# A change to a kernel

A Trainium2 kernel in raw Bass. Each change is traced through the code before it is run; then its result is given, and at the end why.

## The inputs

From the reference program:

~~~python
D_MODEL = 1024
BATCH = 1
SEQ = 256
DEPTH = 2
GRID_W = 64
CTX_LEN = 256
N_MIXERS = 3
CHUNK = 64
EPS = 1e-6
ALPHA = (2 * DEPTH) ** 0.25
BETA = (8 * DEPTH) ** -0.25
M_INNER = 2 * D_MODEL
M_HEADS = 4
M_DV = M_INNER // M_HEADS
M_DQK = M_DV // 2
M_CONV = 3
A_HEADS = 8
A_QLORA = 384
A_KVLORA = 256
A_DNOPE = 128
A_DROPE = 64
A_DV = 128
ROPE_BASE = 10000.0
Q_BLOCK = 128
G_HEADS = 4
G_DK = D_MODEL // (2 * G_HEADS)
G_DV = D_MODEL // G_HEADS
G_RANK = 16
G_TAU = 16.0
FFN_DIM = 2816
FFN_CONV = 3
D_MIX = D_MODEL
N_MIXERS_2 = 4
GROUP_W = D_MIX // N_MIXERS_2
N_PARTS = 10
D_IN = N_PARTS * GROUP_W
CONV_A_K = 31
DIFF_HEADS = 4
DIFF_DQK = GROUP_W // (2 * DIFF_HEADS)
DIFF_DV = 2 * DIFF_DQK
ROPE_HALF = DIFF_DQK // 2
CHUNK_2 = 128
SG_GROUPS = 4
SG_DIM = GROUP_W // SG_GROUPS
CONV_D_K = 3
D_FF = 4 * D_MODEL
_drawn_inputs = setup_inputs
def setup_inputs(seed=0):
    out = dict(first_inputs(seed))
    for name, value in second_inputs(seed + 1).items():
        if name != "x":
            out[name + "_2"] = value
    return out
def setup_inputs(seed=0):
    import zlib
    import numpy as np
    out = dict(_drawn_inputs(seed))
    spreads = {}
    factors = {'ada_b': 3.916,
     'ffn_conv_b': 8.0,
     'm_conv_b': 6.625,
     'm_norm_g': 8.0,
     'a_w_dq': 8.0,
     'a_q_norm': 8.0,
     'a_w_uq': 8.0,
     'a_w_dkv': 4.399,
     'a_kv_norm': 8.0,
     'a_w_ukv': 3.143,
     'a_w_out': 4.073,
     'conv_a_b_2': 8.0,
     'ln_a_g_2': 7.239,
     'ln_a_b_2': 64.0,
     'lam_q1_2': 3.938,
     'lam_k1_2': 5.672,
     'lam_q2_2': 8.0,
     'lam_k2_2': 8.0,
     'subln_g_2': 7.194,
     'sg_ln_g_2': 7.737,
     'sg_ln_b_2': 64.0,
     'sg_b_2': 7.562,
     'norm2_g_2': 3.477}
    for name, (base, spread) in spreads.items():
        noise = np.random.default_rng([zlib.crc32(name.encode()), seed]).standard_normal(out[name].shape)
        drawn = base * np.exp(spread * noise) if base else spread * noise
        out[name] = jnp.asarray(drawn.astype(out[name].dtype))
    for name, factor in factors.items():
        out[name] = (out[name] * factor).astype(out[name].dtype)
    return out
~~~

## The kernel

This version passes the check below. Parts that the changes do not touch are left out, as marked.

~~~python
import math
from contextlib import ExitStack
import numpy as np
import concourse.bass as bass
from concourse import mybir
F32 = mybir.dt.float32
F32R = mybir.dt.float32r
ALU = mybir.AluOpType
ACT = mybir.ActivationFunctionType
AX_X = mybir.AxisListType.X
P = 128
D = 1024
DT = D // P
CTX = 256
T = 512
LAT = slice(CTX, T)
EPS = 1e-6
# ... lines 18 to 31 left out
ADA_PACE = {"og": (1, 1), "up": (0, 1), "v": (1, 1), "qk": (1, 1), "mo": (1, 1), "f1": (0, 1), "z0": (0, 1), "z1": (0, 1),
# ... lines 33 to 35 left out
def rng(full):
    return slice(0, T) if full else LAT
# ... lines 38 to 40 left out
    def __init__(self, name, source, k_tiles, groups, full=True, token_major=False, freed_by="act", row0=0,
                 kc=None):
        self.name, self.source, self.k_tiles, self.groups = name, source, k_tiles, groups
        self.full, self.token_major, self.freed_by, self.row0 = full, token_major, freed_by, row0
        self.width = len(groups[0])
# ... lines 46 to 51 left out
def plan():
# ... lines 53 to 80 left out
        full = l == 0
# ... lines 82 to 106 left out
    for u, (ph, g, c, _, _) in enumerate(units):
        count, every = ADA_PACE.get(ph.name, ADA_PACE.get(ph.name[:2], (1, 2)))
# ... lines 109 to 126 left out
nsq_after = list(np.cumsum([8, 8, 2, 3, 8, 8] + [8, 2, 2, 1, 1, 8] * 2 + [8]).tolist())
# ... lines 128 to 147 left out
def two_stacks(nc, A):
    with ExitStack() as ctx:
# ... lines 150 to 152 left out
        def sem(name):
            if name not in sems:
                sems[name] = ctx.enter_context(nc.semaphore(name))
            return sems[name]
# ... lines 157 to 163 left out
        ones = sb("ones", [P, P])
        ident = sb("ident", [P, P])
# ... lines 166 to 168 left out
        small = sb("small", [P, 64])
# ... lines 170 to 174 left out
        TMP = xv[:, 8 * T:16 * T].rearrange("p (t n) -> p t n", n=T)
        V = xv[:, :].rearrange("p (s e) -> p s e", e=4 * T)
        MEAN, RSTD = TMP[:, 6], TMP[:, 7]
# ... lines 178 to 190 left out
        WD = wgt[:, 0:3072].rearrange("p (d n) -> p d n", d=2)
# ... lines 192 to 247 left out
        PS = ctx.enter_context(nc.psum_tensor("PS", [P, 8, T], F32))
# ... lines 249 to 251 left out
        def SQ(n):
            return TMP[:, 4 + n % 2]
# ... lines 254 to 256 left out
        def _(sp):
# ... lines 258 to 264 left out
            sp.dma_start(crow[:].rearrange("p v k -> p (v k)"), A["crow"][0:1, :].broadcast_to([P, 2 * D])).then_inc(sem("crow_in0"), 16)
# ... lines 266 to 279 left out
        def _(pool):
# ... lines 281 to 317 left out
            pool.dma_start(crow[:].rearrange("p v k -> p (v k)"), A["crow"][1:2, :].broadcast_to([P, 2 * D])).then_inc(sem("crow_in1"), 16)
# ... lines 319 to 327 left out
            for l in range(2):
# ... lines 329 to 331 left out
                for g in range(4):
                    pool.dma_start(sgb[64 * (g % 2):64 * (g % 2) + 64, g // 2, :],
                                   A["sgb"][l, g:g + 1, :].broadcast_to([64, P])).then_inc(sem("mix_in"), 16)
            pool.wait_ge(sem("final"), 8)
# ... lines 336 to 342 stand in the diff
                    for k in range(8):
                        at = m * UNIT + k * P
                        mm = pe.matmul(PS[:, 7, 2 * m:2 * m + 2], xv[:, at:at + P], cond[:, 0, k, :],
                                       start=(k == 0), stop=(k == 7))
                    if m % 2:
                        mm.then_inc(sem("ada_sum"), 1)
                pe.wait_ge(sem("first_scale"), 16)
                for m in range(8, 16):
                    for v in range(2):
                        at = v * UNIT + (m - 8) * P
                        mm = pe.matmul(PS[:, 7, 2 * m + v:2 * m + v + 1], first_acc[:, at:at + P], ones[:, 0:1],
                                       start=True, stop=True)
                    if m % 2:
                        mm.then_inc(sem("ada_sum"), 1)
            def linear(name, hi, lo, ready=(), each=None, behind=None, between=None):
                ph = LIN[name]
                for what, value in ready:
                    pe.wait_ge(sem(what), value)
                r = rng(ph.full)
                for g in range(len(ph.groups)):
                    for c, ks in enumerate(ph.chunks):
                        u = ph.u0 + g * ph.nch + c
                        s = w_slot(u)
                        pe.wait_ge(sem("w_split"), u + 1)
                        for m in range(ph.tpg):
                            t = ph.t0 + g * ph.tpg + m
                            if c == 0 and t >= BANKS:
                                freed, n = TILES[t - BANKS]
                                pe.wait_ge(sem(f"free_{freed}"), n)
                            for kk, k in enumerate(ks):
                                if each and g == 0 and m == 0:
                                    pe.wait_ge(sem(each[0]), each[1] + k + 1)
                                if ph.token_major:
                                    at = slice(kk * ph.width, (kk + 1) * ph.width)
                                    pairs = [(hi(k)[:, m * P:(m + 1) * P], w_hi[:, s, at]),
                                             (hi(k)[:, m * P:(m + 1) * P], w_lo[:, s, at]),
                                             (lo(k)[:, m * P:(m + 1) * P], w_hi[:, s, at])]
                                    out = PS[:, t % BANKS, 0:ph.width]
                                else:
                                    at = slice(kk * ph.width + m * P, kk * ph.width + (m + 1) * P)
                                    pairs = [(w_hi[:, s, at], hi(k)), (w_hi[:, s, at], lo(k)), (w_lo[:, s, at], hi(k))]
                                    out = PS[:, t % BANKS, r]
                                for i, (a, b) in enumerate(pairs):
                                    mm = pe.matmul(out, a, b, start=(k == 0 and i == 0),
                                                   stop=(k == ph.k_tiles - 1 and i == 2))
                            if c == ph.nch - 1:
                                mm.then_inc(sem("tile_done"), 1)
                            elif m == ph.tpg - 1:
                                mm.then_inc(sem("unit_used"), 1)
                        if between:
                            between(g, c)
                    if behind:
                        behind(g)
            def sum_squares(n, bank, cols, lhs, width):
                for i in range(n):
                    if i == 0:
                        if ncall[0] > 0:
                            pe.wait_ge(sem("var"), ncall[0])
                        ncall[0] += 1
                    nsq[0] += 1
# ... lines 403 to 422 stand in the diff
            mx = (lambda k: m_hi[:, k, :], lambda k: m_lo[:, k, :])
            heads = (hs_hi, lambda k: m_lo[:, k, :])
            hx = lambda full: (lambda k: h_hi[:, k, rng(full)], lambda k: h_lo[:, k, rng(full)])
            hid = lambda full: (lambda k: hid_hi[:, k, rng(full)], lambda k: hid_lo[:, k, rng(full)])
            linear("up", *h0, each=("h_lo", 0))
            linear("v", *mx, each=("up_lo", 0))
            def gate_products():
                pe.wait_ge(sem("gate_wlo"), 1)
                for k in range(16):
                    w = slice(k * 16, (k + 1) * 16)
                    for i, (a, b) in enumerate(((gate_hi, m_hi), (gate_hi, m_lo), (gate_lo, m_hi))):
                        mm = pe.matmul(PS[0:16, 4, :], a[:, w], b[:, k, :], start=(k == 0 and i == 0), stop=(k == 15 and i == 2))
                mm.then_inc(sem("gate_mm"), 1)
# ... lines 436 to 441 left out
            def gate_columns():
                pe.wait_ge(sem("gate_m"), 1)
                pe.wait_ge(sem("gate_pre"), 4)
                for i in range(4):
                    for b in range(4):
                        at = 16 * i + 4 * b
                        mm = pe.transpose(PS[:, 4, at:at + 4], gates[:, 2 + i, b * P:(b + 1) * P], ident[0:4, 0:4])
                mm.then_inc(sem("gcol_t"), 1)
# ... lines 450 to 457 left out
            def gate_tile(h, b):
                ph, n = LIN["og"], 4 * h + b
                for c in range(4):
# ... lines 461 to 467 left out
                    for kk in range(2):
                        k, at = 2 * c + kk, slice(kk * T, (kk + 1) * T)
                        tok = slice(b * P, (b + 1) * P)
                        for i, (x, w) in enumerate(((m_hi[:, k, tok], w_hi), (m_hi[:, k, tok], w_lo), (m_hi[:, 8 + k, tok], w_hi))):
                            mm = pe.matmul(PS[:, 6 + n % 2, :], x, w[:, w_slot(u), at],
                                           start=(k == 0 and i == 0), stop=(k == 7 and i == 2))
                    if c < 3 and b == 3:
                        mm.then_inc(sem("unit_used"), 1)
                mm.then_inc(sem("tile_done"), 1)
            def head_scores(h):
# ... lines 478 to 480 left out
                for b in range(4):
                    if h:
                        pe.wait_ge(sem("pv_used"), 4 * h - 4 + (1, 1, 2, 3)[b])
                    bank, cols = score_span(b)
                    for kk in range(2):
                        mm = pe.matmul(PS[:, bank, cols], qk[:, 2 * h + kk, b * P:(b + 1) * P],
                                       qk[:, 8 + 2 * h + kk, 0:CTX if b < 2 else T], start=(kk == 0), stop=(kk == 1))
                    mm.then_inc(sem("scores"), 1)
            def turn_weights(h):
                for b in range(4):
# ... lines 491 to 495 left out
                    for s in range(2 if b < 2 else 4):
                        bank, at = ((4, 5, 3, 3)[s], b * P if s < 2 else (s - 2) * CTX + (b - 2) * P)
                        mm = pe.transpose(PS[:, bank, at:at + P], WD[:, 0, lo + s * P:lo + (s + 1) * P], ident[:])
                mm.then_inc(sem("wt_t"), 1)
            def head_values(h):
                pe.wait_ge(sem("wt"), 3 * (h + 1))
                for b in range(4):
                    n = 2 if b < 2 else 4
                    for s in range(n):
                        at = s * T + b * P if s < 2 else 2 * T + (s - 2) * CTX + (b - 2) * P
                        mm = pe.matmul(PS[:, b, :], WD[:, 1, :][:, at:at + P], V[:, s, h * T:(h + 1) * T],
                                       start=(s == 0), stop=(s == n - 1))
                    mm.then_inc(sem("pv"), 1)
            def turn_heads(h, banks):
# ... lines 510 to 512 left out
                for e in range(4):
                    if e == 3 and h < NH - 1:
                        pe.wait_ge(sem("wraw"), 8 * (h + 2))
                    for b in range(4):
                        mm = pe.transpose(PS[:, banks[e], b * P:(b + 1) * P], gated(h, b)[:, e * P:(e + 1) * P], ident[:])
                    mm.then_inc(sem("hs_t"), 1)
# ... lines 519 to 534 left out
            residual_product("mout", *heads, True, True, ready=[("pv_used", 14)], each=("hs_lo", 0), between=behind_mout)
            def feed_forward(tag, full, n_h):
                mean, n = tag[0] == "f", 11 if tag[0] == "f" else 16
                linear(f"{tag}in0", *hx(full), each=("h_lo", 8 * n_h))
                linear(f"{tag}out0", *hid(full), each=("hid_lo", hid0[tag]))
                linear(f"{tag}in1", *hx(full))
                residual_product(f"{tag}out1", *hid(full), full, mean, each=("hid_lo", hid0[tag] + n))
            feed_forward("f0", True, 1)
# ... lines 543 to 553 stand in the diff
            pe.wait_ge(sem("free_act"), LIN["uqr"].free0 + LIN["uqr"].n_tiles)
            pe.wait_ge(sem("arope_in"), 32)
            for i in range(5):
                src = kr[:, LAT] if i == 4 else qr[:, i, :]
# ... lines 558 to 568 left out
            def mla_values(h):
# ... lines 570 to 572 left out
                for s in range(4):
                    mm = pe.matmul(PS[:, 2 + h % 2, 0:CTX], vm[:, s, h * P:(h + 1) * P],
                                   TMP[:, 2 + s // 2, (s % 2) * CTX:(s % 2 + 1) * CTX], start=(s == 0), stop=(s == 3))
                mm.then_inc(sem("att_o"), 1)
            mla_scores(0)
            for i in range(16):
# ... lines 579 to 583 left out
                for s in range(4):
                    mm = pe.matmul(PS[:, 4 + i % 2, s * P:(s + 1) * P], TMP[:, i % 2, s * P:(s + 1) * P], scale_of(i, 0),
                                   start=True, stop=True)
                mm.then_inc(sem("att_t"), 1)
# ... lines 588 to 590 left out
            residual_product("aout", *hl, False, True, ready=[("o_lo", 8)])
            feed_forward("f1", False, 3)
            item = [16]
# ... lines 594 to 600 stand in the diff
                toks = range(4) if full else range(2, 4)
                def sum_two(first, what):
                    for j in range(2):
                        pe.wait_ge(sem(what), 2 * l + j + 1)
                        mm = pe.matmul(PS[:, 4, r], ones[:], first(j), start=(j == 0), stop=(j == 1))
                    mm.then_inc(sem("xsum"), 1)
                def spatial_gate(g):
                    if g == 3:
                        sum_two(lambda j: z[:, 12 + j, r], "sv_in")
                        pe.wait_ge(sem("lam_prod"), l + 1)
                        pe.matmul(PS[:, 6, 0:2], ones[0:32, :], small[0:32, 48:50], start=True, stop=True)\
                            .then_inc(sem("lam_mm"), 1)
                    if g == 5:
                        sum_squares(2, 5, r, ones[:], n)
                    if g == 6:
                        pe.wait_ge(sem("sv_done"), 2 * (l + 1))
                        pe.wait_ge(sem("lam_exp"), l + 1)
                        for s in toks:
                            for j in range(2):
                                at = (s % 2) * CTX + j * P
                                mm = pe.transpose(PS[:, (6, 4)[s // 2], at:at + P], z[:, 12 + j, s * P:(s + 1) * P], ident[:])
                        mm.then_inc(sem("st_t"), 1)
                    if g == 7:
                        pe.wait_ge(sem("mix_in"), 112 * (l + 1))
                        pe.wait_ge(sem("stok"), l + 1)
                        for j in range(2):
                            for s in toks:
                                for gi in range(2):
                                    c = 2 * j + gi
                                    mm = pe.matmul(PS[64 * gi:64 * gi + 64, 5 + j, s * P:(s + 1) * P],
                                                   stok[:, s, c * 64:(c + 1) * 64], sgw[:, c, :], start=True, stop=True)
                            mm.then_inc(sem("sg_mm"), 1)
# ... lines 633 to 637 left out
                for s in range(4):
                    for j in range(2):
                        mm = pe.transpose(PS[:, 2 + s // 2, (s % 2) * CTX + j * P:(s % 2) * CTX + (j + 1) * P],
                                          z[:, 8 + j, s * P:(s + 1) * P], ident[:])
                    if s % 2:
                        mm.then_inc(sem("vt"), 1)
# ... lines 644 to 648 left out
                pe.wait_ge(sem("var"), ncall[0])
                items = [(h, s) for h in range(4) for s in toks]
                base = item[0]
                def scores(i):
# ... lines 653 to 655 left out
                    for j in range(2):
                        b = 64 * (h % 2) + 32 * j
                        mm = pe.matmul(PS[:, 2 * (i % 2) + j, 0:nk], z[b:b + 32, 4 + h // 2, s * P:(s + 1) * P],
                                       z[b:b + 32, 6 + h // 2, 0:nk], start=True, stop=True)
                    mm.then_inc(sem("att_s"), 1)
                def values(h):
# ... lines 662 to 664 left out
                    for c, nks in ([(slice(0, CTX), 2)] if full else []) + [(LAT, 4)]:
                        for ks in range(nks):
                            mm = pe.matmul(PS[64 * (h % 2):64 * (h % 2) + 64, 6, c], vtok[:, ks, h * 64:(h + 1) * 64],
                                           probs_t[:, ks, c], start=(ks == 0), stop=(ks == nks - 1))
                    mm.then_inc(sem("att_o"), 1)
                scores(0)
                for i, (h, s) in enumerate(items):
# ... lines 672 to 675 left out
                    for ks in range(2 if s < 2 else 4):
                        for j in range(2):
                            mm = pe.matmul(PS[:, 4 + i % 2, ks * P:(ks + 1) * P], probs[:, i % 2, j, ks * P:(ks + 1) * P],
                                           scale_of(i, j), start=(j == 0), stop=(j == 1))
                    mm.then_inc(sem("att_t"), 1)
# ... lines 681 to 684 left out
                for j in range(2):
                    sum_squares(1, 5, r, drot[:, 1, :], n)
                residual_product(f"wo{l}", *hx(full), full, False, ready=[("y_lo", 8 * (l + 1))])
# ... lines 688 to 694 stand in the diff
                    s, w = w_slot(u), A["units_width"][u]
                    act.wait_ge(sem(f"raw_in{s}"), 16 * (u // RING + 1))
                    if u >= RING:
                        act.wait_ge(sem(UNITS[u - RING][3]), UNITS[u - RING][4])
                    act.activation(w_hi[:, s, 0:w], raw[:, s, 0:w], ACT.Copy).then_inc(sem("w_hi"), 1)
                    nsplit[0] += 1
# ... lines 701 to 706 left out
            def only_split(name):
                split_to(LIN[name].u0 + len(LIN[name].groups) * LIN[name].nch + LEAD)
            def square(ap, width):
                if nsq[0] >= 2:
# ... lines 711 to 716 stand in the diff
                act.activation(ap, ap, ACT.Sqrt).then_inc(sem("sd"), 1)
            act.wait_ge(sem("consts_in"), 96)
            act.activation(cond[:].rearrange("p a b c -> p (a b c)"), cond[:].rearrange("p a b c -> p (a b c)"),
# ... lines 720 to 792 left out
            def head_squares(h):
# ... lines 794 to 799 left out
                act.activation(hrs, hrs, ACT.Sqrt).then_inc(sem("hsd"), 1)
# ... lines 801 to 837 left out
            only_split("mout")
            def ln_squares(full, n):
                r = rng(full)
# ... lines 841 to 847 stand in the diff
                for t in range(8):
                    act.wait_ge(sem("xn"), 8 * n + t + 1)
                    act.activation(X[:, t, r], X[:, t, r], ACT.Identity, bias=vec1[:, V1["ln_b"] + col + t:V1["ln_b"] + col + t + 1])\
                        .then_inc(sem("xb"), 1)
                    if n_h is not None and t:
                        hi_tile(n_h, t - 1, full)
                if n_h is not None:
                    hi_tile(n_h, 7, full)
            def hi_tile(n, t, full):
                r = rng(full)
                act.wait_ge(sem("h_made"), 8 * n + t + 1)
                act.activation(h_hi[:, t, r], TMP[:, t % 4, r], ACT.Copy).then_inc(sem("h_hi"), 1)
            def conv_ffn(tag, full):
                r = rng(full)
# ... lines 862 to 895 left out
            def copy_to(aps, full=True):
                def evacuate(i, t):
                    act.wait_ge(sem("tile_done"), t + 1)
                    act.activation(aps(i), PS[:, t % BANKS, rng(full)], ACT.Copy).then_inc(sem("free_act"), 1)
# ... lines 900 to 904 left out
            def c_hi(i):
                act.wait_ge(sem("c_made"), i + 1)
# ... lines 907 to 921 stand in the diff
            phase("uqn", copy_to(lambda i: qn[:, i, :], False))
            phase("uqr", copy_to(lambda i: qr[:, i, :], False))
# ... lines 924 to 930 left out
            def o_hi(h):
                act.wait_ge(sem("att_o"), h + 1)
                act.activation(h_hi[:, h, LAT], PS[:, 2 + h % 2, 0:CTX], ACT.Copy).then_inc(sem("o_hi"), 1)
            only_split("uqr")
            for i in range(16):
                act.wait_ge(sem("att_nb"), i + 1)
                c = 8 * (i % 2)
                act.activation(TMP[:, i % 2, :], PS[:, i % 2, :], ACT.Exp, bias=small[:, 8 + c:9 + c], scale=MLA_SCALE,
                               accum_out=small[:, 9 + c:10 + c]).then_inc(sem("att_e"), 1)
# ... lines 940 to 945 left out
            only_split("aout")
# ... lines 947 to 949 left out
            def squares_behind(name, full):
                ph, r = LIN[name], rng(full)
                for g in range(5):
                    split_to(ph.u0 + min(g + 1, 4) * ph.nch + LEAD)
                    for t in (2 * g - 2, 2 * g - 1) if g else ():
                        act.wait_ge(sem("free_dve"), ph.free0 + t + 1)
# ... lines 956 to 962 stand in the diff
                        ins = act.activation(h_hi[:, t, c], TMP[:, t % 4, c], ACT.Identity,
                                             bias=mod[:, par, 8 * chunk + t, v:v + 1])
                    ins.then_inc(sem("h_hi"), 1)
            ny, item = [0], [16]
            for l in range(2):
                full = l == 0
                r, n = rng(full), (T if full else CTX)
# ... lines 970 to 978 left out
                def z_tile(i, t):
# ... lines 980 to 992 left out
                    if i == 10:
                        act.wait_ge(sem("lam_mm"), l + 1)
                        act.activation(small[:, 50:52], PS[:, 6, 0:2], ACT.Exp).then_inc(sem("lam_exp"), 1)
# ... lines 996 to 1051 left out
                for i, (h, s) in enumerate(items):
# ... lines 1053 to 1055 left out
                    for j in range(2):
                        ins = act.activation(probs[:, i % 2, j, 0:nk], PS[:, 2 * (i % 2) + j, 0:nk], ACT.Exp,
                                             bias=small[:, c + j:c + j + 1], scale=DIFF_SCALE,
                                             accum_out=small[:, c + 2 + j:c + 3 + j])
# ... lines 1060 to 1067 left out
                for j in range(2):
                    act.wait_ge(sem("ot"), 2 * l + j + 1)
                    square(TMP[:, j, r], n)
                    root(RSTD[:, r])
                for j in (2, 3):
                    y_hi(j)
# ... lines 1074 to 1084 stand in the diff
                    s, w = w_slot(u), A["units_width"][u]
                    dve.wait_ge(sem("w_hi"), u + 1)
                    dve.tensor_tensor(w_lo[:, s, 0:w], raw[:, s, 0:w], w_hi[:, s, 0:w].bitcast(F32), ALU.subtract)\
                        .then_inc(sem("w_split"), 1)
                    nsplit[0] += 1
# ... lines 1090 to 1104 left out
            def chained():
                chain[0] += 1
                return chain[0]
            def phase(name, evacuate):
                ph = LIN[name]
                for g in range(len(ph.groups)):
                    split_to(ph.u0 + (g + 1) * ph.nch + LEAD)
                    for m in range(ph.tpg):
# ... lines 1113 to 1118 stand in the diff
                    nmean[0] += 1
                    dve.wait_ge(sem("xsum"), nmean[0])
                else:
                    dve.wait_ge(sem("sq_used"), nsq_after[nvar[0] - 1])
                dve.tensor_scalar(dst, PS[:, bank, cols], 1.0 / count, EPS, ALU.mult, ALU.add).then_inc(sem("var"), 1)
                dve.wait_ge(sem("sd"), nvar[0])
                dve.reciprocal(dst, dst).then_inc(sem("dve_chain"), 1)
                dve.wait_ge(sem("dve_chain"), chained())
            def mean(count, cols):
                nmean[0] += 1
                dve.wait_ge(sem("xsum"), nmean[0])
                dve.tensor_scalar(MEAN[:, cols], PS[:, 4, cols], 1.0 / count, None, ALU.mult).then_inc(sem("dve_chain"), 1)
                dve.wait_ge(sem("dve_chain"), chained())
            def modulation(layer, lo, hi, nv=2, gains=()):
# ... lines 1133 to 1142 left out
                dve.tensor_tensor(mod[:, par, lo:hi, 0:nv], sums, bias, ALU.add).then_inc(sem("mod_read"), 1)
                nmod[0] += 1
                dve.wait_ge(sem("mod_read"), nmod[0])
                for chunk in (1, 4):
                    if lo <= 8 * chunk < hi:
                        scale = mod[:, par, 8 * chunk:8 * chunk + 8, 0:nv]
                        dve.tensor_scalar(scale, scale, 1.0, None, ALU.add).then_inc(sem("dve_chain"), 1)
                        dve.wait_ge(sem("dve_chain"), chained())
                        if gains:
                            g = gains[chunk // 3]
                            gain = vec2[:, g:g + 8].rearrange("p (m v) -> p m v", v=1).broadcast_to([P, 8, nv])
                            dve.tensor_tensor(scale, scale, gain, ALU.mult).then_inc(sem("dve_chain"), 1)
                            dve.wait_ge(sem("dve_chain"), chained())
# ... lines 1156 to 1189 left out
                    dve.tensor_scalar(dst, src, taps[1], bias, ALU.mult, ALU.add).then_inc(sem("dve_chain"), 1)
                    dve.wait_ge(sem("dve_chain"), chained())
                else:
                    dve.tensor_scalar(dst, src, taps[1], None, ALU.mult).then_inc(sem("dve_chain"), 1)
                    dve.wait_ge(sem("dve_chain"), chained())
                dve.scalar_tensor_tensor(out=d[:, :, 1:], in0=s[:, :, 0:CTX - 1], scalar=taps[0], in1=d[:, :, 1:],
                                         op0=ALU.mult, op1=ALU.add).then_inc(sem("dve_chain"), 1)
                dve.wait_ge(sem("dve_chain"), chained())
# ... lines 1198 to 1202 left out
                    ins.then_inc(sem("dve_chain"), 1)
                    dve.wait_ge(sem("dve_chain"), chained())
# ... lines 1205 to 1237 left out
                dve.tensor_scalar(gates[:, 4:6, :], gates[:, 2:4, :], -1.0, None, ALU.mult).then_inc(sem("dve_chain"), 1)
                dve.wait_ge(sem("dve_chain"), chained())
# ... lines 1240 to 1242 left out
                dve.tensor_scalar(gates[:, 2:4, :], gates[:, 2:4, :], 0.0, None, ALU.min).then_inc(sem("dve_chain"), 1)
                dve.wait_ge(sem("dve_chain"), chained())
                dve.tensor_tensor(gates[:, 2:4, :], gates[:, 2:4, :], gates[:, 4:6, :], ALU.subtract)\
                    .then_inc(sem("dve_chain"), 1)
                dve.wait_ge(sem("dve_chain"), chained())
# ... lines 1248 to 1250 left out
                        dve.tensor_tensor_scan(d, s, s, 0.0, op, ALU.bypass).then_inc(sem("dve_chain"), 1)
                        dve.wait_ge(sem("dve_chain"), chained())
                        return
                    dve.tensor_tensor_scan(d[:, 0:CTX][:, ::-1], s[:, 0:CTX][:, ::-1], s[:, 0:CTX][:, ::-1], 0.0, op, ALU.bypass)\
                        .then_inc(sem("dve_chain"), 1)
                    dve.wait_ge(sem("dve_chain"), chained())
                    dve.tensor_tensor_scan(d[:, LAT][:, ::-1], s[:, LAT][:, ::-1], s[:, LAT][:, ::-1], d[:, 0:1], op, ALU.bypass)\
                        .then_inc(sem("dve_chain"), 1)
                    dve.wait_ge(sem("dve_chain"), chained())
# ... lines 1260 to 1284 left out
            def head_weights(h):
                for i in range(8):
# ... lines 1287 to 1289 left out
                    bank, cols = score_span(b)
# ... lines 1291 to 1298 left out
                    .then_inc(sem("dve_chain"), 1)
                dve.wait_ge(sem("dve_chain"), chained())
                dve.tensor_tensor(den, den, floor[:, :, :, h], ALU.max).then_inc(sem("dve_chain"), 1)
                dve.wait_ge(sem("dve_chain"), chained())
                dve.reciprocal(inv, den).then_inc(sem("inv"), 1)
                dve.wait_ge(sem("inv"), h + 1)
                for b in range(4):
# ... lines 1306 to 1308 left out
                    dve.scalar_tensor_tensor(out=WD[:, 0, lo + first:hi], in0=WD[:, 1, lo + first:hi], scalar=inv[:, 1, b:b + 1],
                                             in1=WD[:, 0, lo + first:hi], op0=ALU.mult, op1=ALU.add).then_inc(sem("wsum"), 1)
            def head_gated(h):
# ... lines 1312 to 1316 left out
                dve.tensor_scalar(hrs, hsq, 1.0 / T, EPS, ALU.mult, ALU.add).then_inc(sem("hvar"), 1)
                dve.wait_ge(sem("hsd"), h + 1)
                dve.reciprocal(hrs, hrs).then_inc(sem("hrs"), 1)
# ... lines 1320 to 1331 left out
            dve.tensor_scalar(X[:, :, :], X[:, :, :], ALPHA, None, ALU.mult).then_inc(sem("dve_chain"), 1)
            dve.wait_ge(sem("dve_chain"), chained())
            nacc = [0]
            def residual(name, full, par, chunk, adds=None):
                r = rng(full)
                sq0 = nsq_after[nvar[0]] - 8
                def add_tile(i):
                    dve.wait_ge(sem("free_dve"), LIN[name].free0 + i + 1)
                    if i > 1:
                        dve.wait_ge(sem("tiles_added"), nacc[0])
                    first = X[:, 0, r] if i == 1 else MEAN[:, r]
                    dve.tensor_tensor(MEAN[:, r], first, X[:, i, r], ALU.add).then_inc(sem("tiles_added"), 1)
                    nacc[0] += 1
                def add_square(i):
                    dve.wait_ge(sem("sq_made"), sq0 + i + 1)
                    if i > 1:
                        dve.wait_ge(sem("sq_used"), sq0 + i)
                    n = r.stop - r.start
                    first = SQ(sq0)[:, 0:n] if i == 1 else RSTD[:, r]
                    dve.tensor_tensor(RSTD[:, r], first, SQ(sq0 + i)[:, 0:n], ALU.add)\
                        .then_inc(sem("sq_used"), 2 if i == 1 else 1)
# ... lines 1353 to 1369 left out
            def h_lo_tile(n, t, full):
                r = rng(full)
# ... lines 1372 to 1374 left out
            def layer_norm(n, full, gcol_at, n_h):
                r = rng(full)
# ... lines 1377 to 1386 stand in the diff
                    h_lo_tile(n_h, 6, full)
                    h_lo_tile(n_h, 7, full)
            def conv_ffn(tag, layer, full):
                r = rng(full)
                dve.wait_ge(sem("h_made"), 16 if full else 32)
                dve.tensor_scalar(X[:, :, r], X[:, :, r], ALPHA, None, ALU.mult).then_inc(sem("dve_chain"), 1)
                dve.wait_ge(sem("dve_chain"), chained())
# ... lines 1394 to 1425 left out
            layer_norm(1, True, 8, 2)
            dve.tensor_scalar(X[:, :, LAT], X[:, :, LAT], ALPHA, None, ALU.mult).then_inc(sem("dve_chain"), 1)
# ... lines 1428 to 1434 stand in the diff
                j = i if i < 2 else i - 2
# ... lines 1436 to 1450 stand in the diff
                only_split(name)
            def rotate(i, n, n0, ap, table, bank):
# ... lines 1453 to 1455 left out
                dve.tensor_tensor(ap, ap, table[:, 0, :], ALU.mult).then_inc(sem("dve_chain"), 1)
                dve.wait_ge(sem("dve_chain"), chained())
                dve.tensor_tensor(ap, ap, tmp, ALU.add).then_inc(sem("roped"), 1)
            for i in range(5):
                rotate(i, 5, 0, kr[:, LAT] if i == 4 else qr[:, i, :], arope, 4)
            dve.wait_ge(sem("roped"), 5)
            def mla_probs(i):
                c = 8 * (i % 2)
                dve.wait_ge(sem("att_e"), i + 1)
                dve.reciprocal(small[:, 11 + c:12 + c], small[:, 9 + c:10 + c]).then_inc(sem("dve_chain"), 1)
                dve.wait_ge(sem("dve_chain"), chained())
# ... lines 1467 to 1472 left out
            for i in range(16):
                c = 8 * (i % 2)
                dve.wait_ge(sem("att_s"), i + 1)
                dve.tensor_reduce(small[:, 10 + c:11 + c], PS[:, i % 2, :], AX_X, ALU.max).then_inc(sem("dve_chain"), 1)
                dve.wait_ge(sem("dve_chain"), chained())
                dve.tensor_scalar(small[:, 8 + c:9 + c], small[:, 10 + c:11 + c], -MLA_SCALE, None, ALU.mult)\
# ... lines 1479 to 1486 left out
            dve.wait_ge(sem("vec2_in"), 16)
            modulation(2, 0, 48, gains=(V2["norm1_g_2"], V2["norm2_g_2"]))
# ... lines 1489 to 1495 stand in the diff
                        ins = dve.scalar_tensor_tensor(out=h_lo[:, t, c], in0=TMP[:, t % 4, c], scalar=scalar(par, chunk, t, v),
                                                       in1=h_hi[:, t, c].bitcast(F32), op0=ALU.add, op1=ALU.subtract)
                    ins.then_inc(sem("h_lo"), 1)
                for t in range(8):
                    if t >= 4:
# ... lines 1501 to 1507 stand in the diff
                lo(7)
            def mlp(tag, full, par):
                r = rng(full)
# ... lines 1511 to 1528 left out
            for l in range(2):
# ... lines 1530 to 1541 left out
                def gated_linear_unit():
                    dve.memset(glu[:].rearrange("p j s n -> p (j s n)"), 0.0).then_inc(sem("dve_chain"), 1)
                    dve.wait_ge(sem("dve_chain"), chained())
# ... lines 1545 to 1548 left out
                    ins.then_inc(sem("dve_chain"), 1)
                    dve.wait_ge(sem("dve_chain"), chained())
# ... lines 1551 to 1576 left out
                            .then_inc(sem("dve_chain"), 1)
                        dve.wait_ge(sem("dve_chain"), chained())
                        dve.tensor_scalar(small[:, 53:54], small[:, 52:53], -lam_init, None, ALU.add).then_inc(sem("lam"), 1)
                        dve.tensor_scalar(small[:, 54:55], col(vec2, V2["subln_g_2"] + l), 1.0 - lam_init, None, ALU.mult)\
                            .then_inc(sem("dve_chain"), 1)
                        dve.wait_ge(sem("dve_chain"), chained())
# ... lines 1583 to 1610 left out
                for j in range(2):
# ... lines 1612 to 1615 left out
                    dve.tensor_tensor(out.rearrange("p (c q) -> p c q", q=P), PS[:, 5 + j, r].rearrange("p (c q) -> p c q", q=P),
                                      bias, ALU.add).then_inc(sem("sg_used"), 1)
# ... lines 1618 to 1620 left out
                for j in range(2):
                    dve.tensor_tensor(conv[:, j, r], conv[:, j, r], RSTD[:, r], ALU.mult).then_inc(sem("conv_n"), 1)
# ... lines 1623 to 1625 left out
                def short_conv(j):
                    out = y_slot()
                    dve.tensor_tensor(z[:, 16 + j, r], z[:, 16 + j, r], z[:, 18 + j, r], ALU.mult)\
                        .then_inc(sem("dve_chain"), 1)
                    dve.wait_ge(sem("dve_chain"), chained())
# ... lines 1631 to 1641 left out
                def probabilities(i):
# ... lines 1643 to 1645 left out
                    dve.reciprocal(small[:, c + 6:c + 8], small[:, c + 2:c + 4]).then_inc(sem("dve_chain"), 1)
                    dve.wait_ge(sem("dve_chain"), chained())
                    dve.tensor_tensor(small[:, c + 7:c + 8], small[:, c + 7:c + 8], small[:, 53:54], ALU.mult)\
                        .then_inc(sem("dve_chain"), 1)
                    dve.wait_ge(sem("dve_chain"), chained())
# ... lines 1651 to 1656 left out
                for i, (h, s) in enumerate(items):
# ... lines 1658 to 1661 left out
                    ins.then_inc(sem("dve_chain"), 1)
                    dve.wait_ge(sem("dve_chain"), chained())
                    dve.tensor_scalar(small[:, c:c + 2], small[:, c + 4:c + 6], -DIFF_SCALE, None, ALU.mult).then_inc(sem("att_nb"), 1)
# ... lines 1665 to 1672 left out
                for j in range(2):
                    rstd(5, 64, r, RSTD[:, r])
                    out = y_slot()
                    dve.scalar_tensor_tensor(out=out, in0=TMP[:, j, r], scalar=small[:, 54:55], in1=RSTD[:, r],
                                             op0=ALU.mult, op1=ALU.mult).then_inc(sem("y_made"), 1)
                    dve.wait_ge(sem("y_made"), 6 * l + 5 + j)
                for j in range(2):
                    y_lo(2 + j, 8 * l + 7 + j)
# ... lines 1681 to 1690 stand in the diff
    return np.ascontiguousarray(np.concatenate([arrays[name].reshape(-1, P) for name, _ in spec]).T)
def rope_tables(blocks, freqs):
    n = len(freqs)
# ... lines 1694 to 1766 left out
~~~

## The check

Each version is built for the chip and then run in the instruction-level simulator with its race detector on. The run must end, and the outputs must be finite and agree with the reference within bounds. A version can fail by a data race, a semaphore race, a deadlock, NaN or inf, wrong values, a read of memory that it has not written, or a refusal by the build. The simulator fills memory that was never written with NaN and refuses most reads of bytes that still belong to an earlier tile.

## Change 1, to the kernel above

~~~diff
--- before.py
+++ after.py
@@ -336,7 +336,7 @@
             pool.dma_start(A["out"], X[:, :, LAT]).then_inc(sem("out_done"), 16)
         @block.tensor
         def _(pe):
-            nsq, ncall, nacc = [0], [0], [0]
+            nsq, ncall, nacc, nspread = [0], [0], [0], [0]
             def first_modulation():
                 for m in range(8):
                     pe.wait_ge(sem(f"ada0_in{m // 2}"), 16)
@@ -403,20 +403,38 @@
                     pe.wait_ge(sem("sq_made"), nsq[0])
                     pe.matmul(PS[:, bank, cols], lhs, SQ(nsq[0] - 1)[:, 0:width], start=(i == 0), stop=(i == n - 1))\
                         .then_inc(sem("sq_used"), 1)
+            def token_squares(n, width):
+                if ncall[0] > 0:
+                    pe.wait_ge(sem("var"), ncall[0])
+                ncall[0] += 1
+                for i in range(n):
+                    nsq[0] += 1
+                    pe.wait_ge(sem("sq_made"), nsq[0])
+                    for j in range(width // P):
+                        mm = pe.matmul(PS[:, 5, j:j + 1], SQ(nsq[0] - 1)[:, j * P:(j + 1) * P], ones[:, 0:1],
+                                       start=(i == 0 and j == 0), stop=(i == n - 1 and j == width // P - 1))
+                    mm.then_inc(sem("sq_used"), 1)
+            def spread(cols, width):
+                nspread[0] += 1
+                pe.wait_ge(sem("diag"), nspread[0])
+                pe.matmul(PS[:, 7, cols], ones[:], RSTD[:, 0:width], start=True, stop=True).then_inc(sem("spread"), 1)
             def residual_product(name, hi, lo, full, mean, **more):
-                r = rng(full)
+                r, width = rng(full), T if full else CTX
                 linear(name, hi, lo, **more)
                 if mean:
                     nacc[0] += 7
                     pe.wait_ge(sem("tiles_added"), nacc[0])
                     pe.matmul(PS[:, 4, r], ones[:], MEAN[:, r], start=True, stop=True).then_inc(sem("xsum"), 1)
-                    sum_squares(8, 5, r, ones[:], T if full else CTX)
+                    token_squares(8, width)
                 else:
                     pe.wait_ge(sem("var"), ncall[0])
                     ncall[0] += 1
                     nsq[0] += 8
                     pe.wait_ge(sem("sq_used"), nsq[0])
-                    pe.matmul(PS[:, 5, r], ones[:], RSTD[:, r], start=True, stop=True).then_inc(sem("xsum"), 1)
+                    for j in range(width // P):
+                        mm = pe.matmul(PS[:, 5, j:j + 1], RSTD[:, r][:, j * P:(j + 1) * P], ones[:, 0:1], start=True, stop=True)
+                    mm.then_inc(sem("xsum"), 1)
+                spread(r, width)
             pe.wait_ge(sem("cond"), 1)
             first_modulation()
             h0 = (lambda k: h0_hi[:, k, :], lambda k: h0_lo[:, k, :])
@@ -543,11 +561,11 @@
             hl = (lambda k: h_hi[:, k, LAT], lambda k: h_lo[:, k, LAT])
             linear("dkv", *hx(True), each=("h_lo", 16))
             linear("dkr", *hx(True))
-            sum_squares(2, 5, slice(0, T), ones[:], T)
-            linear("dq", *hl)
+            token_squares(2, T)
+            linear("dq", *hl, behind=lambda g: spread(slice(0, T), T) if g == 0 else None)
             ckv_x = (lambda k: ckv_hi[:, k, :], lambda k: ckv_lo[:, k, :])
-            sum_squares(3, 5, slice(0, CTX), ones[:], CTX)
-            linear("ukn", *ckv_x, ready=[("c_lo", 2)])
+            token_squares(3, CTX)
+            linear("ukn", *ckv_x, ready=[("c_lo", 2)], behind=lambda g: spread(slice(0, CTX), CTX) if g == 0 else None)
             linear("ukv", *ckv_x)
             linear("uqn", lambda k: cq_hi[:, k, :], lambda k: cq_lo[:, k, :], ready=[("c_lo", 5)])
             linear("uqr", lambda k: cq_hi[:, k, :], lambda k: cq_lo[:, k, :])
@@ -594,7 +612,8 @@
             for l in range(2):
                 full = l == 0
                 if l == 0:
-                    sum_squares(8, 5, slice(0, T), ones[:], T)
+                    token_squares(8, T)
+                    spread(slice(0, T), T)
                 linear(f"kv{l}", *hx(True), each=("h_lo", 8 * (4 + 2 * l)))
                 r, n = rng(full), (T if full else CTX)
                 z0 = LIN[f"z{l}"].free0
@@ -688,7 +707,7 @@
                 feed_forward(f"g{l}", full, 5 + 2 * l)
         @block.scalar
         def _(act):
-            nsplit, nsq, nsd, chain = [0], [0], [0], [0]
+            nsplit, nsq, nsd, nwarm = [0], [0], [0], [0]
             def split_to(n):
                 while nsplit[0] < min(n, len(UNITS)):
                     u = nsplit[0]
@@ -711,6 +730,13 @@
                     act.wait_ge(sem("sq_used"), nsq[0] - 1)
                 act.activation(SQ(nsq[0])[:, 0:width], ap, ACT.Square).then_inc(sem("sq_made"), 1)
                 nsq[0] += 1
+            def warm_root():
+                nwarm[0] += 1
+                if nwarm[0] > 1:
+                    act.wait_ge(sem("warm"), nwarm[0] - 1)
+                act.activation(small[:, 36:37], ones[:, 0:1], ACT.Sqrt).then_inc(sem("warm"), 1)
+            def root_columns(n):
+                root(small[:, 24:24 + n])
             def root(ap):
                 nsd[0] += 1
                 act.wait_ge(sem("var"), nsd[0])
@@ -841,7 +867,8 @@
                 for t in range(8):
                     act.wait_ge(sem("xc"), 8 * n + t + 1)
                     square(X[:, t, r], T if full else CTX)
-                root(RSTD[:, r])
+                warm_root()
+                root_columns(4 if full else 2)
             def layer_norm(n, full, col, n_h):
                 ln_squares(full, n)
                 r = rng(full)
@@ -907,15 +934,16 @@
                 dst, src = (ckv_hi[:, i, :], ckv[:, i, :]) if i < 2 else (cq_hi[:, i - 2, :], cq[:, i - 2, :])
                 act.activation(dst, src, ACT.Copy).then_inc(sem("c_hi"), 1)
             phase("dkr", copy_to(lambda i: kr[:, :]))
-            root(RSTD)
+            warm_root()
+            root_columns(4)
             c_hi(0)
             c_hi(1)
             phase("dq", copy_to(lambda i: cq[:, i, :], False))
             for t in range(3):
                 act.wait_ge(sem("free_act"), LIN["dq"].free0 + t + 1)
                 square(cq[:, t, :], CTX)
+            root_columns(2)
             phase("ukn", copy_to(lambda i: kn[:, i, :]))
-            root(MEAN[:, 0:CTX])
             for i in (2, 3, 4):
                 c_hi(i)
             phase("ukv", copy_to(lambda i: vm[:, i % 4, (i // 4) * T:(i // 4 + 1) * T]))
@@ -956,7 +984,8 @@
                         square(X[:, t, r], T if full else CTX)
             def rms(n_h, full, chunk, par):
                 r = rng(full)
-                root(RSTD[:, r])
+                warm_root()
+                root_columns(4 if full else 2)
                 for t in range(8):
                     act.wait_ge(sem("h_made"), 8 * n_h + t + 1)
                     for i, (c, v) in enumerate(halves(full)):
@@ -1074,11 +1103,13 @@
                 squares_behind(f"wo{l}", full)
                 rms(5 + 2 * l, full, 3, l)
                 mlp(f"g{l}", full)
-            root(RSTD[:, LAT])
+            warm_root()
+            root_columns(2)
         @block.vector
         def _(dve):
             nstep = [0]
             nsplit, nvar, chain, nmean, ny, natt, nmod = [0], [0], [0], [0], [0], [0], [0]
+            nspread = [0]
             def split_to(n):
                 while nsplit[0] < min(n, len(UNITS)):
                     u = nsplit[0]
@@ -1113,6 +1144,25 @@
                         evacuate(g * ph.tpg + m, ph.t0 + g * ph.tpg + m)
             def only_split(name):
                 split_to(LIN[name].u0 + len(LIN[name].groups) * LIN[name].nch + LEAD)
+            def spread_rstd(count, width, added=False):
+                nvar[0] += 1
+                nspread[0] += 1
+                n = width // P
+                if added:
+                    nmean[0] += 1
+                    dve.wait_ge(sem("xsum"), nmean[0])
+                else:
+                    dve.wait_ge(sem("sq_used"), nsq_after[nvar[0] - 1])
+                var = small[:, 24:24 + n]
+                dve.tensor_scalar(var, PS[:, 5, 0:n], 1.0 / count, EPS, ALU.mult, ALU.add).then_inc(sem("var"), 1)
+                dve.wait_ge(sem("sd"), nvar[0])
+                dve.reciprocal(var, var).then_inc(sem("dve_chain"), 1)
+                dve.wait_ge(sem("dve_chain"), chained())
+                dve.tensor_tensor(RSTD[:, 0:width].rearrange("p (b q) -> p b q", q=P),
+                                  ident[:].rearrange("p (b q) -> p b q", b=1).broadcast_to([P, n, P]),
+                                  var.rearrange("p (b q) -> p b q", q=1).broadcast_to([P, n, P]), ALU.mult)\
+                    .then_inc(sem("diag"), 1)
+                dve.wait_ge(sem("spread"), nspread[0])
             def rstd(bank, count, cols, dst, added=False):
                 nvar[0] += 1
                 if added:
@@ -1377,10 +1427,10 @@
                 mean(D, r)
                 for t in range(8):
                     dve.tensor_tensor(X[:, t, r], X[:, t, r], MEAN[:, r], ALU.subtract).then_inc(sem("xc"), 1)
-                rstd(5, D, r, RSTD[:, r])
+                spread_rstd(D, T if full else CTX)
                 for t in range(8):
                     dve.scalar_tensor_tensor(out=X[:, t, r], in0=X[:, t, r], scalar=col(vec1, V1["ln_g"] + gcol_at + t),
-                                             in1=RSTD[:, r], op0=ALU.mult, op1=ALU.mult).then_inc(sem("xn"), 1)
+                                             in1=PS[:, 7, r], op0=ALU.mult, op1=ALU.mult).then_inc(sem("xn"), 1)
                     if n_h is not None and t > 1:
                         h_lo_tile(n_h, t - 2, full)
                 if n_h is not None:
@@ -1428,7 +1478,7 @@
             dve.wait_ge(sem("dve_chain"), chained())
             only_split("dkv")
             only_split("dkr")
-            rstd(5, CTX, slice(0, T), RSTD)
+            spread_rstd(CTX, T)
             def c_lo(i):
                 dve.wait_ge(sem("c_hi"), i + 1)
                 dst, src, hi = (ckv_lo, ckv, ckv_hi) if i < 2 else (cq_lo, cq, cq_hi)
@@ -1436,15 +1486,15 @@
                 dve.tensor_tensor(dst[:, j, :], src[:, j, :], hi[:, j, :].bitcast(F32), ALU.subtract).then_inc(sem("c_lo"), 1)
             for t in range(2):
                 dve.scalar_tensor_tensor(out=ckv[:, t, :], in0=ckv[:, t, :], scalar=col(vec1, V1["a_kv_norm"] + t),
-                                         in1=RSTD, op0=ALU.mult, op1=ALU.mult).then_inc(sem("c_made"), 1)
+                                         in1=PS[:, 7, :], op0=ALU.mult, op1=ALU.mult).then_inc(sem("c_made"), 1)
             c_lo(0)
             c_lo(1)
             only_split("dq")
-            only_split("ukn")
-            rstd(5, 3 * P, slice(0, CTX), MEAN[:, 0:CTX])
+            spread_rstd(3 * P, CTX)
             for t in range(3):
                 dve.scalar_tensor_tensor(out=cq[:, t, :], in0=cq[:, t, :], scalar=col(vec1, V1["a_q_norm"] + t),
-                                         in1=MEAN[:, 0:CTX], op0=ALU.mult, op1=ALU.mult).then_inc(sem("c_made"), 1)
+                                         in1=PS[:, 7, 0:CTX], op0=ALU.mult, op1=ALU.mult).then_inc(sem("c_made"), 1)
+            only_split("ukn")
             for i in (2, 3, 4):
                 c_lo(i)
             for name in ("ukv", "uqn", "uqr"):
@@ -1489,7 +1539,7 @@
             layer_norm(3, False, 24, None)
             def rms(n_h, full, par, chunk):
                 r = rng(full)
-                rstd(5, D, r, RSTD[:, r], added=n_h > 4)
+                spread_rstd(D, T if full else CTX, added=n_h > 4)
                 def lo(t):
                     dve.wait_ge(sem("h_hi"), 8 * n_h + t + 1)
                     for c, v in halves(full):
@@ -1501,7 +1551,7 @@
                         dve.wait_ge(sem("h_lo"), 8 * n_h + t - 3)
                     for c, v in halves(full):
                         ins = dve.scalar_tensor_tensor(out=TMP[:, t % 4, c], in0=X[:, t, c], scalar=scalar(par, chunk + 1, t, v),
-                                                       in1=RSTD[:, c], op0=ALU.mult, op1=ALU.mult)
+                                                       in1=PS[:, 7, c], op0=ALU.mult, op1=ALU.mult)
                     ins.then_inc(sem("h_made"), 1)
                     if t:
                         lo(t - 1)
@@ -1681,10 +1731,10 @@
                 residual(f"wo{l}", full, l, 2, "squares")
                 rms(5 + 2 * l, full, l, 3)
                 mlp(f"g{l}", full, l)
-            rstd(5, D, LAT, RSTD[:, LAT], added=True)
+            spread_rstd(D, CTX, added=True)
             for t in range(8):
                 dve.scalar_tensor_tensor(out=X[:, t, LAT], in0=X[:, t, LAT], scalar=col(vec2, V2["final_g_2"] + t),
-                                         in1=RSTD[:, LAT], op0=ALU.mult, op1=ALU.mult).then_inc(sem("final"), 1)
+                                         in1=PS[:, 7, LAT], op0=ALU.mult, op1=ALU.mult).then_inc(sem("final"), 1)
 def tiles_of(a):
     return np.ascontiguousarray(a.T.reshape(-1, P, a.shape[0]).transpose(1, 0, 2))
 def columns_of(arrays, spec):
~~~

### Trace

1. Hunks in order.
- PE gains counter `nspread`, `token_squares` (bank 5, columns 0..3) and `spread` (semaphores `diag` and `spread`, bank 7).
- `residual_product` uses both. The added branch sums RSTD into bank 5 columns.
- PE dkv/dq/ukn: token sums, with spreads moved `behind` group 0 of dq and ukn.
- PE l == 0: `token_squares(8, T)` and a spread.
- ACT: `chain` is replaced by `nwarm`. `warm_root` writes small column 36, and `root_columns` works on small columns 24..27.
- ACT order: the dq root moves before `phase("ukn")`.
- DVE: `spread_rstd`. Consumers read `PS[:, 7, ...]` instead of RSTD or MEAN, and `only_split("ukn")` moves after the cq products.

2. Arithmetic of `token_squares`. The stationary operand is SQ block j [128 features, 128 tokens] and the moving operand is `ones[:, 0:1]`, so the output [128,1] holds per-token sums. That is a legal PSUM output of one fp32 column. For i=0, j=0 `start` is true; for j=1..3 it is false. Do columns 1..3 pick up old data? The Trainium skill's PSUM page says that a first matmul clears the written-bits of the whole bank over the quadrants written. All four quadrants are written, so j=1..3 overwrite at i=0 and add at i=1..7. Last trip: i=7, j=3 stops. For width 256, j runs 0..1. The sum is right.

3. Added branch. `RSTD[:, r][:, j*P:(j+1)*P]` takes the columns where `add_square` wrote. Each matmul has `start=True` on its own column. Later starts clear bits, not data, and nothing accumulates there afterwards.

4. `spread`. DVE writes RSTD block b as ident times var[:, b]; ones.T @ that gives element q = var[q, b] on every partition. Columns 0..width-1 land at `PS[:, 7, cols]`, with cols = r in `residual_product`. For LAT, the 256 entries land at 256..511, and consumers read LAT. Token block j of width matches block j of r. Correct. One matmul writes 512 fp32, exactly one bank.

5. Operands. The diagonal product has two SBUF inputs, ident and small, both starting at partition 0, so they share a quadrant. Shapes are [P,n,P] on each side. The `scalar_tensor_tensor` reads one PSUM tensor (bank 7) and one SBUF tensor, within the one-PSUM-input rule. Matmul operands come from SBUF. Ones and ident were already used by PE matmuls whose completions DVE and ACT have waited on.

6. Counts of `var`, `sd` and `sq_used`. `token_squares` increments `ncall` once and `nsq` n times, as `sum_squares` did. Calls of 8, 8, 2, 3, 8, 8 match `nsq_after` = 8, 16, 18, 21, 29, 37. DVE waits `nsq_after[nvar[0] - 1]` after its increment, as before. The l=0 rms has n_h=5-1=4, so `added` is false and the PE sum is `token_squares(8, T)`. Its next cumulative value is 45. Added calls wait `xsum` with `nmean` raised, and PE increments `xsum` on the last column matmul. ACT roots: dkv, then dq, in the same order as `var`. Counts agree.

7. Count of spreads. PE: four residual products with mean, dkv, dq, one at l=0, then wo0, g0, wo1 and g1. DVE: four layer norms, two latents, rms 4..7, and the final one: 4+2+4+1 = 11. PE: 4+2+1+4 = 11. Equal.

8. Can dq deadlock? DVE: `only_split("dkr")`, then `spread_rstd(CTX, T)` waits `spread` >= 3. PE reaches that spread only after dq group 0, which waits `w_split` for its units. DVE and ACT have split to the end of dkr plus LEAD. ACT next sits at `c_hi(0)`, waiting `c_made`. So group 0 must fit in LEAD units. UNIT is 1024 columns (`m * UNIT + k * P`, k to 7). With 128-wide groups all eight k-tiles fit one unit; with one 384-wide group four units would be needed. The plan lines, LEAD and dq's grouping are left out. The guard `if g == 0` points to several groups. On the printed lines no cycle is shown, yet this stays an exposure.

9. Banks for that group. dq tiles need tiles t-BANKS freed: dkv, dkr or earlier. ACT and DVE have evacuated those before reaching the root. No cycle there.

10. ukn. PE after dq runs `token_squares(3, CTX)`. ACT has finished `phase("dq")` and squares three tiles, waiting `sq_used` as PE goes. `root_columns(2)` waits `var`. DVE passes `only_split("dq")`, whose `w_hi` values ACT's dq phase produced, then waits `sq_used` 21, `sd`, writes diag and waits spread 4. PE needs ukn group 0: `c_lo` 2 is done, and there are two k-tiles. A 512-wide group of two k-tiles is one unit, covered by any lead of one. Its tiles need the dq tiles freed, which ACT did. Up to four result tiles sit in banks without evacuation, which is legal when the group has no more tiles than BANKS. The moved `only_split("ukn")` does not block, because ACT splits ahead only in `phase("ukn")`, after the root.

11. Bank 7 lifetime. Is it overwritten while DVE reads? After a layer norm or rms, PE's next linear waits `h_lo` through k=7 in group 0, hence after all eight reads. After layer_norm(3), the next bank 7 write waits `diag`, issued later on DVE's in-order queue. ckv reads precede `c_lo` 2, waited by ukn; cq reads precede `c_lo` 5, waited by uqn.

12. Does a spread destroy modulation sums pending in bank 7? First modulation columns 0..31 are consumed before the first h. DVE reads modulation(2) after layer_norm(3). Spreads for aout and f1 write only columns 256..511. The full spread at l == 0 waits `diag`, issued after modulation's `mod_read` wait. The later modulation sums are made in left-out lines, so their positions relative to the mout, f0 and ukn spreads cannot be confirmed. `gate_tile` also uses bank 7, but well before mout's spread.

13. RSTD and small. RSTD is rewritten by diag after `xsum` (the PE read is done) in added cases; after the wait on `spread`, PE's read is done before any later write. RSTD[:, 0:256] is written and read at LAT-only stages; the printed users there are LAT only. small 24..27 and 36: printed users are 8..11, 16..19, 48..54. Layer-head scalars are left out, though they would be finished by then. `var` is written by DVE, rooted by ACT after `var`, inverted after `sd`, and read after `dve_chain`. Each step is ordered. `warm` has ACT waiting on its own earlier increment, with a single incrementer.

14. Names. ACT's `chain` vanishes; no printed ACT line uses it. `root_columns` calls `root`, defined before any call runs.

15. Weighing. The arithmetic, counts and orders close. The riskiest access is the DVE read of bank 7 after a spread, closed by `dve.wait_ge(sem("spread"), nspread[0])` and, against overwriting, by the `h_lo`/`c_lo` waits. The residual doubts are dq group 0 against LEAD (a hang) and unseen modulation sums in bank 7. A pass is the forecast.

Verdict before the run: it passes the check (chance of passing: 77 in 100).

### Result

The version passed the check. It also gave the right result on a Trainium2 chip.

## Why change 1 passed

A near version deadlocked:

~~~text
DeadlockException: Deadlock detected!
simulate(): machine quiescent with 30 timeline(s) still parked — deadlock:
  core 0 I-1474: parked on SemWait { wait: SyncWait { sync_type: semaphore, id: 135, ant_name: Some("xb"), wait_mode: sem_ge_imm, wait_value: Some(17), wait_reg: None }, receive_overhead_ns: 35 }
  core 0 I-15981: parked on SemWait { wait: SyncWait { sync_type: semaphore, id: 128, ant_name: Some("tile_done"), wait_mode: sem_ge_imm, wait_value: Some(143), wait_reg: None }, receive_overhead_ns: 8 }
[cut]
~~~

From that version to this one:

~~~diff
--- before.py
+++ after.py
@@ -943,6 +943,6 @@
                 act.wait_ge(sem("free_act"), LIN["dq"].free0 + t + 1)
                 square(cq[:, t, :], CTX)
+            root_columns(2)
             phase("ukn", copy_to(lambda i: kn[:, i, :]))
-            root_columns(2)
             for i in (2, 3, 4):
                 c_hi(i)
@@ -1491,9 +1491,9 @@
             c_lo(1)
             only_split("dq")
-            only_split("ukn")
             spread_rstd(3 * P, CTX)
             for t in range(3):
                 dve.scalar_tensor_tensor(out=cq[:, t, :], in0=cq[:, t, :], scalar=col(vec1, V1["a_q_norm"] + t),
                                          in1=PS[:, 7, 0:CTX], op0=ALU.mult, op1=ALU.mult).then_inc(sem("c_made"), 1)
+            only_split("ukn")
             for i in (2, 3, 4):
                 c_lo(i)
~~~

The weakest place is `linear("ukn", ..., behind=lambda g: spread(...) if g == 0 else None)`. After ukn's first group, PE stops in `spread` at `pe.wait_ge(sem("diag"), nspread[0])`. DVE raises `diag` only after `dve.wait_ge(sem("sd"), nvar[0])`, and ACT raises `sd` in `root_columns(2)`. That root must therefore not need anything PE does after group 0.

In the passing version ACT calls `root_columns(2)` before `phase("ukn", ...)`, and DVE calls `spread_rstd(3 * P, CTX)` before `only_split("ukn")`. The root then needs only `var`, which DVE raises once the three squares are summed.

In the near version ACT first evacuated all of ukn, waiting on `tile_done`, and only then took the root. Tiles of later groups stand behind PE's spread: PE waits for `diag`, DVE for `w_hi` or `sd`, ACT for `tile_done`; the cut message does not show which of the two DVE waits for. DVE's earlier `only_split("ukn")` also needs `w_hi` increments that ACT makes inside that phase. The parked wait `tile_done` >= 143 is likely ACT's. The wait `xb` >= 17 is likely downstream, since that count belongs to a later layer norm. The message names neither engine.

The deciding rule comes from the code: each engine's stream runs in order, so a wait cannot stand before the step that lets its increment happen. The simulator and chip runs of this version agree.

The trace in hindsight. The forecast was right. Step 10 decided it: it follows `var`, `sd`, diag and spread 4, and notes that ACT splits ahead "only in `phase("ukn")`, after the root". It does not say that ukn's later groups would close a cycle were the root after that phase. Step 12 is false where it says that DVE reads modulation(2) after layer_norm(3): by the printed line numbers `modulation(2, 0, 48, ...)` stands directly before `layer_norm(3, False, 24, None)`. The slip is harmless, since the read comes earlier and the full spread at l == 0 still waits a later `diag`. Step 13's list of printed users of `small` omits the second stack's `small[:, c:c + 8]`, whose `c` is left out. Recounted: the `nsq_after` values 8, 16, 18, 21, 29, 37, 45 and eleven spreads on each side hold.

Step 8 rests on left-out LEAD and dq grouping, step 10 on an assumed group width, and step 12 on unseen modulation lines. The pass settles that dq's group 0 does not hang and that no modulation sum in bank 7 is spoiled in this run.

To carry over. When a matmul that waits on another engine is placed between groups of a linear phase, check that the engines feeding it reach their part before any evacuation or weight split that needs the later groups of that phase.
